# A change to a kernel

A Trainium2 kernel in Tile for eight cores. Each change is traced through the code before it is run; then its result is given, and at the end why.

## The inputs

From the reference program:

~~~python
D_MODEL = 1024
BATCH = 1
SEQ = 256
DEPTH = 2
GRID_W = 64
CTX_LEN = 256
N_MOD = 9
D_FF = 2816
NA_HEADS = 8
NA_HEAD_DIM = 64
NA_WIDTH = NA_HEADS * NA_HEAD_DIM
NA_KH = 8
NA_KW = 16
POOL_WINDOWS = (2, 4, 8, 16)
POOL_GROUPS = len(POOL_WINDOWS)
POOL_WIDTH = D_MODEL - NA_WIDTH
POOL_GROUP_DIM = POOL_WIDTH // POOL_GROUPS
EVEN_IN_WIDTH = 3 * NA_WIDTH + POOL_WIDTH
EVEN_MIX_WIDTH = NA_WIDTH + POOL_WIDTH
CONV_WIDTH = D_MODEL
CONV_K = 3
N_EVEN = (DEPTH + 1) // 2
N_ODD = DEPTH // 2
RMS_EPS = 1e-6
NEG_INF = -1e30
kernel_name = "hybrid_natten_pool_shortconv_dit"
_drawn_inputs = setup_float32
def setup_float32(seed: int = 0) -> dict:
    key = jax.random.key(0)
    ks = jax.random.split(key, 18)
    D = D_MODEL
    def nrm(k, shape, s):
        return jax.random.normal(k, shape, jnp.float32) * s
    return {
        "x": nrm(ks[0], (BATCH, SEQ, D), 1.0),
        "c": nrm(ks[1], (BATCH, D), 1.0),
        "ctx": nrm(ks[2], (BATCH, CTX_LEN, D), 1.0),
        "c_ctx": nrm(ks[3], (D,), 1.0),
        "mod_w": nrm(ks[4], (DEPTH, D, N_MOD * D), 0.5 * D ** -0.5),
        "mod_b": nrm(ks[5], (DEPTH, N_MOD * D), 0.01),
        "norm_g": 1.0 + nrm(ks[6], (DEPTH, 3, D), 0.02),
        "ffn_w13": nrm(ks[7], (DEPTH, 2, D, 2 * D_FF), D ** -0.5),
        "ffn_w2": nrm(ks[8], (DEPTH, 2, D_FF, D), D_FF ** -0.5),
        "even_w_in": nrm(ks[9], (N_EVEN, D, EVEN_IN_WIDTH), D ** -0.5),
        "even_w_out": nrm(ks[10], (N_EVEN, EVEN_MIX_WIDTH, D), EVEN_MIX_WIDTH ** -0.5),
        "na_rpb": nrm(ks[11], (N_EVEN, NA_HEADS, 2 * NA_KH - 1, 2 * NA_KW - 1), 0.1),
        "pool_w": nrm(ks[12], (N_EVEN, POOL_GROUPS, POOL_GROUP_DIM, POOL_GROUP_DIM), POOL_GROUP_DIM ** -0.5),
        "pool_scale": 1.0 + nrm(ks[13], (N_EVEN, POOL_WIDTH), 0.1),
        "conv_w_in": nrm(ks[14], (N_ODD, D, 3 * CONV_WIDTH), D ** -0.5),
        "conv_w": nrm(ks[15], (N_ODD, CONV_K, CONV_WIDTH), CONV_K ** -0.5),
        "conv_w_out": nrm(ks[16], (N_ODD, CONV_WIDTH, D), CONV_WIDTH ** -0.5),
        "final_g": 1.0 + nrm(ks[17], (D,), 0.02),
    }
def setup_float32(seed=0):
    import zlib
    import numpy as np
    out = dict(_drawn_inputs(seed))
    spreads = {}
    factors = {'mod_b': 3.06, 'norm_g': 3.816, 'na_rpb': 8.0, 'final_g': 2.892}
    for name, (base, spread) in spreads.items():
        noise = np.random.default_rng([zlib.crc32(name.encode()), seed]).standard_normal(out[name].shape)
        drawn = base * np.exp(spread * noise) if base else spread * noise
        out[name] = jnp.asarray(drawn.astype(out[name].dtype))
    for name, factor in factors.items():
        out[name] = (out[name] * factor).astype(out[name].dtype)
    return out
def setup_inputs():
    return {k: jnp.asarray(v).astype(jnp.bfloat16) for k, v in setup_float32(0).items()}
~~~

## The kernel

This version passes the check below. Parts that the changes do not touch are left out, as marked.

~~~python
import numpy as np
import ml_dtypes
from concourse import bass, mybir
BF = mybir.dt.bfloat16
F32 = mybir.dt.float32
FP = mybir.dt.float16
I32 = mybir.dt.int32
ACT = mybir.ActivationFunctionType
ALU = mybir.AluOpType
AX = mybir.AxisListType
ALL = ("core_a", "core_b", "hbm")
EPS = 1e-6
NEG = -1e30
HID = 352
RA, RB, RC = -3.334410949664985, 4.997395048512424, 0.37551865
MW = [128, 128, 96]
def input_shard_spec():
    return {
        "ffn_w2": (None, None, ALL, None),
        "na_rpb": (None, ALL, None, None),
        "pool_w": (None, ("core_a", "core_b"), "hbm", None),
        "pool_scale": (None, ("core_a", "core_b")),
        "conv_w": (None, None, ALL),
        "conv_w_out": (None, ALL, None),
    }
def _consts():
    ident = np.eye(128, dtype=np.float32)
    anti = ident[::-1]
    sel = np.zeros((128, 16), np.float32)
# ... lines 30 to 46 left out
    epsm = np.zeros((128, 128), np.float32)
    for p in range(4):
        epsm[p] = np.float32(ml_dtypes.bfloat16(left))
# ... lines 50 to 52 left out
def kernel(tc, ins, outs):
    nc = tc.nc
    out = outs[0]
    V, S, G, T, Q = nc.vector, nc.scalar, nc.gpsimd, nc.tensor, nc.sync
# ... lines 57 to 59 left out
    scr = nc.dram_tensor("rpb_scratch", [7, 128], BF)
# ... lines 61 to 66 left out
    ):
        rcv = [cm.tile([128, 1024], BF, name=f"rcv{i}") for i in range(8)]
        hnb = [cm.tile([128, 8, 8, 16], FP, name=f"hn{i}") for i in range(10)]
        mdr = [cm.tile([128, 24, 2], F32, name=f"mdr{i}") for i in range(6)]
        fin = [cm.tile([128, 1024], BF, name=f"fin{i}") for i in range(2)]
# ... lines 72 to 75 left out
        with tc.manual_schedule(engines=engines), tc.collective(replica_groups=groups, shared_outs=shared, sems=56) as cc:
            nsem = [0]
            def bcast(dst, src, **kw):
                sem = cc.sems[nsem[0]]
                nsem[0] += 1
                inc = cc.remote_dma_broadcast_einops(dst, src, remote_sem=sem, **kw)
                cc.wait_inc(sem, inc, acquire=[dst])
            def psum(tag, shape, dt=F32):
                return pp.tile(shape, dt, name="ps_" + tag, tag=tag)
            base = cm.tile([128, 656], BF, name="base")
            S.dma_start(out=base[:], in_=base_c[:])
            rowsA = wk.tile([16, 128], BF, name="rowsA", bufs=1)
# ... lines 88 to 92 left out
            xin = wk.tile([64, 1024], BF, name="xin", bufs=1)
# ... lines 94 to 97 left out
            rowsB = wk.tile([120, 128], BF, name="rowsB", bufs=1)
# ... lines 99 to 103 left out
            def load_mw(l, g):
                t = mwp.tile([128, 8, 384], BF, name="mw", tag="mw")
                v = ins["mod_w"][l].rearrange("(k p) n -> p k n", p=128)
                mwt[l, g] = t
                return [Q.dma_start(out=t[:], in_=v[:, :, bass.ds(pid * 384 + 3072 * g, 384)])]
            def after(inst, *loads):
                for load in loads:
                    for d in load():
                        tc.add_manual_dep(
                            d.ins, inst.ins.name,
                            mybir.DependencyInfo(mybir.DependencyClass.Sync, mybir.DependencyReason.DATA),
                            reason="load window")
            mw00 = mwp.tile([128, 8, 384], BF, name="mw", tag="mw")
# ... lines 117 to 119 left out
            def load_ffn(l, i):
                t = wp.tile([128, 8, 2 * HID], BF, name=f"w13_{l}{i}")
                v = ins["ffn_w13"][l, i].rearrange("(k p) n -> p k n", p=128)
                u = wp.tile([128, 3, 1024], BF, name=f"w2_{l}{i}")
                w = ins["ffn_w2"][l, i]
                w13t[l, i], w2t[l, i] = t, u
                return (
                    lambda: [Q.dma_start(out=t[:, :, 0:HID], in_=v[:, :, bass.ds(pid * HID, HID)])],
                    lambda: [Q.dma_start(out=t[:, :, HID:2 * HID], in_=v[:, :, bass.ds(pid * HID + 2816, HID)])],
                    lambda: [Q.dma_start(out=u[:, 0:2, :], in_=w[0:256].rearrange("(j p) n -> p j n", p=128)),
                             Q.dma_start(out=u[0:96, 2, :], in_=w[256:352])],
                )
            ldf = {(l, i): load_ffn(l, i) for l in range(2) for i in range(2)}
            ev = ins["even_w_in"][0].rearrange("(k p) n -> p k n", p=128)
            wkq = wp.tile([128, 8, 128], BF, name="wkq")
            wvu = wp.tile([128, 8, 128], BF, name="wvu")
            wcomb = wp.tile([128, 1024], BF, name="wcomb")
            wop = wp.tile([128, 1024], BF, name="wop")
            pq = Q.snap(pid // 2)
            pmat = wp.tile([128, 2, 256], BF, name="pmat")
            pw = wp.tile([64, 128], BF, name="pw")
            def load_kq():
                return [Q.dma_start(out=wkq[:, :, 0:64], in_=ev[:, :, bass.ds(pid * 64 + 512, 64)]),
                        Q.dma_start(out=wkq[:, :, 64:128], in_=ev[:, :, bass.ds(pid * 64, 64)])]
            def load_vu():
                return [Q.dma_start(out=wvu[:, :, 0:64], in_=ev[:, :, bass.ds(pid * 64 + 1024, 64)]),
                        Q.dma_start(out=wvu[:, :, 64:128], in_=ev[:, :, bass.ds(pid * 64 + 1536, 64)])]
            def load_eout():
                return [
                    Q.dma_start(out=pw[:], in_=ins["pool_w"][0, 0]),
                    Q.dma_start(out=wop[:], in_=ins["even_w_out"][0, bass.ds(pq * 128 + 512, 128), :]),
                    Q.dma_start(out=wcomb[0:64, :], in_=ins["even_w_out"][0, bass.ds(pid * 64, 64), :]),
                    Q.dma_start(out=pmat[:],
                                in_=pool_c[bass.ds(pq, 1), :, :].rearrange("o (j p) n -> p (o j) n", p=128)),
                ]
            wcv = wp.tile([128, 8, 3, 128], BF, name="wcv")
            cv = ins["conv_w_in"][0].rearrange("(k p) n -> p k n", p=128)
            wco = wp.tile([128, 1024], BF, name="wco")
            def load_cv(j):
                return lambda: [Q.dma_start(out=wcv[:, :, j, :], in_=cv[:, :, bass.ds(pid * 128 + 1024 * j, 128)])]
            def load_wco():
                return [Q.dma_start(out=wco[:], in_=ins["conv_w_out"][0])]
            ones = cm.tile([128, 128], BF, name="ones")
            V.memset(ones[:], 1.0 / 1024.0)
            one1 = cm.tile([128, 64], BF, name="one1")
            V.memset(one1[:], 1.0)
            pA = psum("m", [128, 16], BF)
            T.transpose(pA[:], rowsA[:], ident[0:16, 0:16])
            scf = cm.tile([128, 8, 2], F32, name="scf")
            S.activation(scf[:].rearrange("p k s -> p s k"), pA[:].rearrange("p (s k) -> p s k", s=2), ACT.Silu)
            sc = cm.tile([128, 8, 2, 2], BF, name="sc")
            V.tensor_copy(sc[:, :, 0, :], scf[:])
            V.tensor_tensor(sc[:, :, 1, :], scf[:], sc[:, :, 0, :], ALU.subtract)
            md = {}
            def warm(n):
                w = psum("w", [128, 512])
                for _ in range(n):
                    T.matmul(w[:], lhsT=ident, rhs=base[:, 0:512], start=True, stop=True)
            def mods(l, g):
                t = mwt[l, g]
                pm = psum("m", [128, 3, 2, 2])
                for j in range(3):
                    for k in range(8):
                        T.matmul(pm[:, j], lhsT=t[:, k, j * 128:(j + 1) * 128], rhs=sc[:, k],
                                 start=k == 0, stop=k == 7)
                pay = wk.tile([128, 3, 2], F32, name="mpay", tag="mpay")
                r = V.tensor_reduce(pay[:], pm[:].rearrange("p j h s -> p j s h"), AX.X, ALU.add)
                i = l * 3 + g
                bcast(mdr[i][:], pay[:], repeat="R p j s -> S p (R j) s")
                return r
            def mods_in(l, g):
                i = l * 3 + g
                m = cm.tile([128, 24, 2], F32, name=f"md{i}")
                bsrc = (colB if l == 0 else colC)[:, 24 * g:24 * g + 24]
                V.tensor_tensor(m[:], mdr[i][:], bsrc.unsqueeze(2).to_broadcast([128, 24, 2]), ALU.add)
                n = 2 if (l == 0 and g < 2) else 1
                gs = cm.tile([128, 2, 8], F32, name=f"gs{i}")
                for s in range(n):
                    V.scalar_tensor_tensor(gs[:, s, :], m[:, 8:16, s], 1.0, gcol(l, g), ALU.add, ALU.mult)
                gt = cm.tile([128, 2, 8], F32, name=f"gt{i}")
                for s in range(n):
                    V.tensor_scalar(gt[:, s, :], m[:, 16:24, s], 1.0 if g == 1 else 0.5, None, ALU.mult)
                md[l, g] = (gs, m, gt)
            def bk(ap):
                return ap.unsqueeze(2).to_broadcast([128, 8, 16])
            def rstd_sqrt(v, n, P=128):
                q = wk.tile([P, n], F32, name="nq", tag=f"nq{n}")
                S.activation(q[:], v, ACT.Sqrt, scale=RC * RC)
                r = wk.tile([P, n], F32, name="nr", tag=f"nr{n}")
                V.reciprocal(r[:], q[:])
                return r
            def rstd(v, n, P=128, mid=None):
                return rstd_b(*rstd_a(v, n, P), n, P, mid)
            def rstd_a(v, n, P=128):
                y = wk.tile([P, n], F32, name="ny", tag=f"ny{n}")
                V.tensor_scalar(y[:].bitcast(I32), v.bitcast(I32), -0.5, 1597463007.0, ALU.mult, ALU.add)
                a = wk.tile([P, n], F32, name="na", tag=f"na{n}")
                V.tensor_tensor(a[:], y[:], y[:], ALU.mult)
                h = wk.tile([P, n], F32, name="nb", tag=f"nb{n}")
                V.tensor_tensor(h[:], a[:], v, ALU.mult)
                return y, h
            def rstd_b(y, h, n, P=128, mid=None):
                q = wk.tile([P, n], F32, name="nq", tag=f"nq{n}")
                V.scalar_tensor_tensor(q[:], h[:], RA, h[:], ALU.add, ALU.mult)
                if mid:
                    mid()
                r = wk.tile([P, n], F32, name="nr", tag=f"nr{n}")
                V.scalar_tensor_tensor(r[:], q[:], RB, y[:], ALU.add, ALU.mult)
                return r
            nh = [0]
            nr = [0]
            def next_rcv():
                i = nr[0] % 8
                nr[0] += 1
                return rcv[i]
            def a2a(rc, ysb, lo=0, hi=1024):
                bcast(rc[:, lo:hi], ysb[:, lo:hi], rearrange="R (S t) d -> S (R t) d")
            class Chain:
                def __init__(self, rc, x_old, gate, name, tag):
                    self.rc, self.x_old, self.gate, self.name, self.tag = rc, x_old, gate, name, tag
                def res(self, norm=True):
                    self.res_a(norm)
                    self.res_b()
                def res_a(self, norm=True):
                    ss = psum(self.tag, [128, 256])
                    ps, self.st = ss[:, 0:128].rearrange("p (k t) -> p k t", k=8), ss[:, 128:144]
                    for k in range(8):
                        T.matmul(ps[:, k, :], lhsT=self.rc[:, k * 128:(k + 1) * 128], rhs=sel, start=True, stop=True)
                    if norm:
                        T.matmul(self.st, lhsT=epsm, rhs=one1[:, 0:16], start=True, stop=False)
                    self.t1 = wk.tile([128, 8, 16], F32, name="t1", tag="t1")
                    V.tensor_tensor(self.t1[:], ps, bk(self.gate), ALU.mult)
                def res_b(self):
                    xn = cm.tile([128, 8, 16], F32, name=self.name)
                    V.tensor_tensor(xn[:], self.t1[:], self.x_old, ALU.add)
                    sq = wk.tile([128, 8, 16], BF, name="sq", tag="sq")
                    S.activation(sq[:], xn[:], ACT.Square)
                    self.x, self.sq = xn, sq
                def scale(self, gcols):
                    self.xg = wk.tile([128, 8, 16], F32, name="xg", tag="xg")
                    V.tensor_tensor(self.xg[:], self.x[:], bk(gcols), ALU.mult)
                def stat(self):
                    for k in range(8):
                        T.matmul(self.st, lhsT=ones[:], rhs=self.sq[:, k, :], start=False, stop=k == 7)
                def norm_a(self):
                    self.yh = rstd_a(self.st, 16)
                def norm_b(self, shift):
                    return self.modulate(rstd_b(*self.yh, 16), shift)
                def norm(self, shift, root=False):
                    self.stat()
                    return self.modulate((rstd_sqrt if root else rstd)(self.st, 16), shift)
                def modulate(self, r, shift):
                    xr = wk.tile([128, 8, 16], F32, name="xr", tag="xr")
                    V.tensor_tensor(xr[:], self.xg[:], r[:].unsqueeze(1).to_broadcast([128, 8, 16]), ALU.mult)
                    self.z = wk.tile([128, 8, 16], FP, name="z", tag="z", bufs=4)
                    return V.tensor_tensor(self.z[:], xr[:], bk(shift), ALU.add)
                def send(self):
                    return send_hn(self.z[:])
            def send_hn(z):
                i = nh[0] % 10
                nh[0] += 1
                bcast(hnb[i][:], z, repeat="R p k t -> S p R k t")
                return hnb[i]
            def evict_y(y0, y1):
                ysb = wk.tile([128, 1024], BF, name="ysb", tag="ysb", bufs=3)
                rc = next_rcv()
                S.copy(ysb[:, 0:512], y0[:])
                a2a(rc, ysb, 0, 512)
                e = V.tensor_copy(ysb[:, 512:1024], y1[:])
                a2a(rc, ysb, 512, 1024)
                return e, rc
            def ffn(hn, l, i, fill, split=True):
                w13, w2 = w13t[l, i], w2t[l, i]
                def at(n):
                    for f in fill.get(n, ()):
                        f()
                hs = []
                rc = next_rcv()
                for m in range(3):
                    mp = MW[m]
                    ps = psum(f"ab{m}", [128, 2, 128])
                    for ab in range(2):
                        for k in range(8):
                            T.matmul(ps[0:mp, ab, :], lhsT=w13[:, k, ab * HID + m * 128:ab * HID + m * 128 + mp],
                                     rhs=hn[:, :, k, :], start=k == 0, stop=k == 7)
                        if ab == 0:
                            at(2 * m)
                    at(("p", m))
                    sa = wk.tile([128, 128], F32, name="sa", tag=f"sa{m}")
                    si = S.activation(sa[0:mp, :], ps[0:mp, 0, :], ACT.Silu)
                    if m == 0 and "early" in fill:
                        after(si, *fill["early"])
                    h = wk.tile([128, 128], BF, name="h", tag=f"h{m}")
                    V.tensor_tensor(h[0:mp, :], sa[0:mp, :], ps[0:mp, 1, :], ALU.mult)
                    hs.append(h)
                    at(2 * m + 1)
                ysb = wk.tile([128, 1024], BF, name="ysb", tag="ysb", bufs=3)
                for n in range(2):
                    y = psum(f"y{n}", [128, 512])
                    for m in range(3):
                        mp = MW[m]
                        T.matmul(y[:], lhsT=hs[m][0:mp, :], rhs=w2[0:mp, m, n * 512:(n + 1) * 512],
                                 start=m == 0, stop=m == 2)
                        at(6 + 3 * n + m)
                    e = S.copy(ysb[:, n * 512:(n + 1) * 512], y[:])
                    if split:
                        a2a(rc, ysb, n * 512, (n + 1) * 512)
                if "evict" in fill:
                    after(e, *fill["evict"])
                if not split:
                    a2a(rc, ysb)
                return rc
            pX = psum("y0", [128, 8, 64], BF)
            for k in range(8):
                T.transpose(pX[:, k, :], xin[:, k * 128:(k + 1) * 128], ident[0:64, 0:64])
            sq4 = wk.tile([128, 4, 8, 16], BF, name="sq4", bufs=1)
            S.activation(sq4[:].rearrange("p c k t -> p k c t"), pX[:].rearrange("p k (c t) -> p k c t", c=4), ACT.Square)
            xr4 = cm.tile([128, 4, 8, 16], F32, name="xr4")
            V.tensor_copy(xr4[:].rearrange("p c k t -> p k c t"), pX[:].rearrange("p k (c t) -> p k c t", c=4))
            rowsC = wk.tile([84, 128], BF, name="rowsC", bufs=1)
# ... lines 340 to 343 left out
            rrow = wk.tile([7, 128], BF, name="rrow", bufs=1)
# ... lines 345 to 353 left out
            def mod_block(pm, j):
                for k in range(8):
                    i = T.matmul(pm, lhsT=mw00[:, k, j * 128:(j + 1) * 128], rhs=sc[:, k], start=k == 0, stop=k == 7)
                return i
# ... lines 358 to 360 left out
            pay = wk.tile([128, 3, 2], F32, name="mpay", tag="mpay")
            def pay0():
                V.tensor_reduce(pay[:, 0:2], pm[:, 0:2].rearrange("p j h s -> p j s h"), AX.X, ALU.add)
                bcast(mdr[0][:, 0:16], pay[:, 0:2], repeat="R p j s -> S p (R j) s")
                after(mmi, ldf[0, 0][1])
# ... lines 366 to 368 left out
            colB = cm.tile([128, 120], F32, name="colB")
            V.tensor_copy(colB[:, 0:72], pB[:, 0:72])
            V.tensor_scalar(colB[:, 72:120], pB[:, 72:120], RC, None, ALU.mult)
            xn4 = wk.tile([128, 4, 8, 16], F32, name="xn4", bufs=1)
            def norm4(c2):
                V.tensor_tensor(xn4[:, 2 * c2:2 * c2 + 2], xr4[:, 2 * c2:2 * c2 + 2],
                                r4[:, 32 * c2:32 * c2 + 32].rearrange("p (c t) -> p c t", c=2).unsqueeze(2)
                                .to_broadcast([128, 2, 8, 16]), ALU.mult)
            norm4(1)
            warm(10)
            hn0 = [None] * 4
            m = cm.tile([128, 24, 2], F32, name="md0")
            V.tensor_tensor(m[:, 0:16], mdr[0][:, 0:16], colB[:, 0:16].unsqueeze(2).to_broadcast([128, 16, 2]), ALU.add)
            gs = cm.tile([128, 2, 8], F32, name="gs0")
            for s in (1, 0):
                V.scalar_tensor_tensor(gs[:, s, :], m[:, 8:16, s], 1.0, gcol(0, 0), ALU.add, ALU.mult)
            for c4 in (2, 3, 0, 1):
                s = c4 // 2
                xg = wk.tile([128, 8, 16], F32, name="xg", tag="xg")
                V.tensor_tensor(xg[:], xn4[:, c4], bk(gs[:, s, :]), ALU.mult)
                z = wk.tile([128, 8, 16], FP, name="z", tag="z", bufs=4)
# ... lines 390 to 396 left out
            gt = cm.tile([128, 2, 8], F32, name="gt0")
            md[0, 0] = (gs, m, gt)
            def gate_pay():
                mod_block(pm[:, 2], 2)
                V.tensor_reduce(pay[:, 2:3], pm[:, 2:3].rearrange("p j h s -> p j s h"), AX.X, ALU.add)
                bcast(mdr[0][:, 16:24], pay[:, 2:3], repeat="R p j s -> S p (R j) s")
            def gate0():
                V.tensor_tensor(m[:, 16:24], mdr[0][:, 16:24],
                                colB[:, 16:24].unsqueeze(2).to_broadcast([128, 8, 2]), ALU.add)
                V.tensor_scalar(gt[:].rearrange("p s k -> p k s"), m[:, 16:24], 0.5, None, ALU.mult)
            xres = [xr4[:, c4] for c4 in range(4)]
            braw = wk.tile([128, 2, 4, 64], BF, name="braw", bufs=1)
# ... lines 409 to 412 left out
            colC = cm.tile([128, 84], F32, name="colC")
            fg = colC[:, 76:84]
            bias = cm.tile([128, 2, 256], BF, name="bias")
            def small_in():
                pC = psum("w", [128, 84], BF)
                T.transpose(pC[:], rowsC[:], ident[0:84, 0:84])
                V.tensor_copy(colC[:, 0:76], pC[:, 0:76])
                V.tensor_scalar(colC[:, 76:84], pC[:, 76:84], RC, None, ALU.mult)
            def bias_in():
                for i in range(2):
                    V.tensor_tensor(bias[:, i, :], braw[:, i].rearrange("p a b -> p (a b)"), maskc, ALU.add)
            ch = [None] * 4
            hn1 = [None] * 4
            def R(c):
                return lambda: ch[c].res()
            def X(c, lg):
                return lambda: ch[c].scale(md[lg][0][:, c // 2, :])
            def N(c, lg, *loads, root=False):
                return lambda: after(ch[c].norm(md[lg][1][:, 0:8, c // 2], root), *loads)
            def start_chain(c, rc, lg, tag):
                ch[c] = Chain(rc, xres[c], md[lg][2][:, c // 2, :], f"{tag}_{c}", "sm"[c % 2])
            fw = {}
            def fold0():
                pP = psum("w", [128, 64], BF)
                T.transpose(pP[:], pw[:], ident[0:64, 0:64])
                fw["t"] = wk.tile([128, 64], BF, name="pwT", bufs=1)
                V.tensor_scalar(fw["t"][:], pP[:], colC[:, 75:76], None, ALU.mult)
            def fold1(n):
                def f():
                    pW = psum("w", [128, 512])
                    T.matmul(pW[64:128, :], lhsT=fw["t"][:], rhs=wop[:, n * 512:(n + 1) * 512], start=True, stop=True)
                    S.copy(wcomb[64:128, n * 512:(n + 1) * 512], pW[64:128, :])
                return f
            lm = lambda l, g: (lambda: load_mw(l, g))
            L1 = (0, 1)
            def S3():
                hn1[3] = ch[3].send()
            rc = ffn(hn0[2], 0, 0, {"evict": [lm(0, 1), load_kq, load_vu], 8: [small_in]}, False)
            start_chain(2, rc, (0, 0), "x1")
            rc = ffn(hn0[3], 0, 0, {1: [gate_pay], 5: [gate0, R(2)], "evict": [load_eout]}, False)
            start_chain(3, rc, (0, 0), "x1")
            mods(0, 1)
            rc = ffn(hn0[0], 0, 0, {3: [bias_in], 5: [R(3), lambda: mods_in(0, 1), X(2, L1)], 6: [N(2, L1)],
                                    "evict": [lm(0, 2), ldf[0, 1][0]]}, False)
            start_chain(0, rc, (0, 0), "x1")
            hn1[2] = ch[2].send()
            rc = ffn(hn0[1], 0, 0, {0: [X(3, L1), N(3, L1)], 1: [S3, fold0], 4: [R(0)],
                                    5: [X(0, L1), fold1(0)], 8: [fold1(1)], 7: [N(0, L1)],
                                    "evict": [ldf[0, 1][1]]})
            start_chain(1, rc, (0, 0), "x1")
            hn1[0] = ch[0].send()
            kc = cm.tile([64, 4, 128], FP, name="kc")
            vc = cm.tile([128, 4, 64], FP, name="vc")
            qc = cm.tile([64, 2, 128], FP, name="qc")
            uc = cm.tile([128, 2, 64], FP, name="uc")
            order4 = (2, 3, 0, 1)
            def proj_k(c, tag):
                ps = psum(tag, [64, 128])
                for k in range(8):
                    T.matmul(ps[:], lhsT=wkq[:, k, 0:64], rhs=hn1[c][:, :, k, :], start=k == 0, stop=k == 7)
                S.copy(kc[:, c, :], ps[:])
            def proj_q(c, tag):
                ps = psum(tag, [64, 128])
                for k in range(8):
                    T.matmul(ps[:], lhsT=wkq[:, k, 64:128], rhs=hn1[c][:, :, k, :], start=k == 0, stop=k == 7)
                S.mul(qc[:, c, :], ps[:], 0.125)
            identh = cm.tile([128, 128], FP, name="identh")
            V.tensor_copy(identh[:], ident)
            vut = {}
            def proj_vu(c, tag, out=True):
                ps = psum(tag, [128, 128])
                n = 128 if c < 2 else 64
                for k in range(8):
                    T.matmul(ps[0:n, :], lhsT=wvu[:, k, 0:n], rhs=hn1[c][:, :, k, :], start=k == 0, stop=k == 7)
                vut[c] = wk.tile([128, 128], FP, name="vut", tag="vut")
                if out:
                    V.tensor_copy(vut[c][0:n], ps[0:n])
                return ps
            def trans_vu(c, tag):
                n = 128 if c < 2 else 64
                pv = psum(tag, [128, 128], FP)
                T.transpose(pv[:, 0:n], vut[c][0:n], identh[0:n, 0:n])
                if c < 2:
                    V.tensor_copy(uc[:, c, :], pv[:, 64:128])
                V.tensor_copy(vc[:, c, :], pv[:, 0:64])
            proj_k(2, "ab0")
            S.preload_act_table(ACT.Sqrt)
            proj_vu(2, "ab1")
            proj_k(3, "ab2")
            proj_vu(3, "m")
            R(1)()
            X(1, L1)()
            trans_vu(2, "w")
            sps = [psum(f"y{i}", [128, 512]) for i in range(2)]
            N(1, L1, ldf[0, 1][2], lm(1, 0), ldf[1, 0][0], root=True)()
            S.preload_act_table(ACT.Exp)
            hn1[1] = ch[1].send()
            trans_vu(3, "w")
            proj_q(0, "ab1")
            proj_k(0, "ab0")
            proj_vu(0, "ab2")
            mods(0, 2)
            T.matmul(sps[0][:, 256:512], lhsT=qc[:, 0, :], rhs=kc[:, 2:4].rearrange("p c t -> p (c t)"),
                     start=True, stop=True)
            T.matmul(sps[0][:, 0:128], lhsT=anti, rhs=bias[:, 0, 0:128], start=True, stop=False)
            T.matmul(sps[0][:, 0:128], lhsT=qc[:, 0, :], rhs=kc[:, 0, :], start=False, stop=True)
            trans_vu(0, "w")
            nms = wk.tile([128, 3], F32, name="nms", bufs=1)
# ... lines 521 to 531 left out
            mix = cm.tile([128, 256], BF, name="mix")
            pes, dgs, pts = [], [], []
            for i in range(2):
                nm = wk.tile([128, 1], F32, name="nm", tag="nm")
# ... lines 536 to 540 left out
                pe = wk.tile([128, 512], FP, name="pe", tag="pe")
                sm = wk.tile([128, 1], F32, name="sm", tag="sm")
# ... lines 543 to 548 left out
            def recip(i):
                rs = wk.tile([128, 1], F32, name="rs", tag="rs")
                V.reciprocal(rs[:], pes[i][1][:])
                dg = wk.tile([128, 128], FP, name="dg", tag="dg")
                V.tensor_scalar(dg[:], ident, rs[:], None, ALU.mult)
                dgs.append(dg)
            def probs(i):
                pt = [psum(t, [128, 2, 128]) for t in (("m", "ab0"), ("ab2", "ab1"))[i]]
                for j in range(4):
                    T.matmul(pt[j // 2][:, j % 2, :], lhsT=pes[i][0][:, j * 128:(j + 1) * 128], rhs=dgs[i][:],
                             start=True, stop=True)
                p = wk.tile([128, 4, 128], FP, name="pts", tag="pts")
                S.copy(p[:, 2:4], pt[1][:])
                pts.append(p)
                return lambda: V.tensor_copy(p[:, 0:2], pt[0][:])
            def attend(i):
                po = psum(("y0", "s")[i], [128, 128])
                for j in (2, 3, 0, 1):
                    T.matmul(po[0:64, :], lhsT=vc[:, j, :], rhs=pts[i][:, j, :], start=j == 2, stop=j == 1)
                V.tensor_copy(mix[0:64, i * 128:(i + 1) * 128], po[0:64, :])
# ... lines 569 to 581 left out
            for i in range(2):
                ys = []
                if i == 1:
                    attend(1)
                for n in range(2):
                    y = psum(("m", "ab0", "y0", "y1")[2 * i + n], [128, 512])
                    T.matmul(y[:], lhsT=mix[:, i * 128:(i + 1) * 128], rhs=wcomb[:, n * 512:(n + 1) * 512],
                             start=True, stop=True)
                    ys.append(y)
                xres[i] = ch[i].x[:]
                e, rc = evict_y(*ys)
                start_chain(i, rc, L1, "x2")
            after(e, ldf[1, 0][1])
            S.preload_act_table(ACT.Sqrt)
            mods_in(0, 2)
            warm(2)
            L = (0, 2)
            hn = [None, None]
            late = {}
            def N1(lg, *loads, root=False):
                def f():
                    N(1, lg, *loads, root=root)()
                    hn[1] = ch[1].send()
                late["f"] = f
            def chains(L, fill, nw, l0, l1):
                R(0)()
                X(0, L)()
                fill()
                N(0, L, *l0, root=True)()
                S.preload_act_table(ACT.Silu)
                hn[0] = ch[0].send()
                R(1)()
                X(1, L)()
                warm(nw)
                N1(L, *l1)
            chains(L, lambda: mods(1, 0), 10, [ldf[1, 0][2]], [lm(1, 1)])
            def S0():
                hn[0] = ch[0].send()
            def ffn_stage(l, i, lg, nx, fa, fb, ea, eb):
                rc = ffn(hn[0], l, i, {**fa, "evict": ea})
                for c in range(2):
                    xres[c] = ch[c].x[:]
                start_chain(0, rc, lg, f"x{l}{i}")
                rc = ffn(hn[1], l, i, {0: [lambda: mods_in(*nx)], 2: [R(0), X(0, nx)], 4: [lambda: ch[0].stat()],
                                       ("p", 2): [lambda: ch[0].norm_a()],
                                       5: [lambda: ch[0].norm_b(md[nx][1][:, 0:8, 0])], 6: [S0], "evict": eb})
                start_chain(1, rc, lg, f"x{l}{i}")
            ffn_stage(0, 1, (0, 2), (1, 0), {0: [late["f"]]}, None,
                      [load_cv(1), load_cv(2), load_cv(0)], [ldf[1, 1][0]])
            mods(1, 1)
            warm(3)
            N1((1, 0), load_wco)
            ffn_stage(1, 0, (1, 0), (1, 1), {0: [R(1), X(1, (1, 0))], 2: [late["f"]]}, None,
                      [lm(1, 2), ldf[1, 1][1]], [ldf[1, 1][2]])
            S.preload_act_table(ACT.Sqrt)
            warm(7)
            R(1)()
            X(1, (1, 1))()
            N1((1, 1), root=True)
            for c in range(2):
                xres[c] = ch[c].x[:]
            zp = cm.tile([128, 258], F32, name="zp")
            V.memset(zp[:, 0:1], 0.0)
            V.memset(zp[:, 257:258], 0.0)
            pj = [psum(f"ab{j}", [128, 2, 128]) for j in range(3)]
            cgs = cm.tile([128, 2, 128], F32, name="cgs")
            tap = lambda j: colC[:, 72 + j:73 + j]
            cb = [cm.tile([128, 128], F32, name=f"cb{c}") for c in range(2)]
            def conv_in(c, js):
                for j in js:
                    for k in range(8):
                        T.matmul(pj[j][:, c, :], lhsT=wcv[:, k, j, :], rhs=hn[c][:, :, k, :],
                                 start=k == 0, stop=k == 7)
            def conv_z(c):
                S.copy(cgs[:, c], pj[1][:, c])
                V.tensor_tensor(zp[:, 1 + 128 * c:129 + 128 * c], cgs[:, c], pj[2][:, c], ALU.mult)
            def conv_ab(c):
                a = wk.tile([128, 128], F32, name="ca", tag="ca")
                S.mul(a[:], zp[:, 128 * c:128 * c + 128], tap(0))
                V.scalar_tensor_tensor(cb[c][:], zp[:, 128 * c + 1:128 * c + 129], tap(1), a[:], ALU.mult, ALU.add)
            def conv_de(c, lo, hi):
                V.scalar_tensor_tensor(cd[c][:, lo:hi], zp[:, 128 * c + 2 + lo:128 * c + 2 + hi], tap(2), cb[c][:, lo:hi],
                                       ALU.mult, ALU.add)
                V.tensor_tensor(ce[c][:, lo:hi], cd[c][:, lo:hi], pj[0][:, c, lo:hi], ALU.mult)
            def conv_out(c):
                ys = []
                for n in range(2):
                    y = psum(f"y{n}", [128, 512])
                    T.matmul(y[:], lhsT=ce[c][:], rhs=wco[:, n * 512:(n + 1) * 512], start=True, stop=True)
                    ys.append(y)
                return ys
            late["f"]()
# ... lines 674 to 676 left out
            cd = [cm.tile([128, 128], F32, name=f"cd{c}") for c in range(2)]
            ce = [cm.tile([128, 128], BF, name=f"ce{c}") for c in range(2)]
            conv_de(0, 0, 127)
            mods(1, 2)
            warm(1)
            conv_in(1, (1, 2))
            conv_z(1)
            conv_in(1, (0,))
# ... lines 685 to 687 left out
            conv_ab(1)
            mods_in(1, 2)
            conv_de(1, 0, 128)
            warm(4)
            R(0)()
            ys = conv_out(1)
            L = (1, 2)
            X(0, L)()
            N(0, L, root=True)()
            hn[0] = ch[0].send()
            ysb = wk.tile([128, 1024], BF, name="ysb", tag="ysb", bufs=3)
            rc = next_rcv()
            for n in range(2):
                S.copy(ysb[:, 512 * n:512 * n + 512], ys[n][:])
                a2a(rc, ysb, 512 * n, 512 * n + 512)
            S.preload_act_table(ACT.Silu)
            start_chain(1, rc, (1, 1), "x5")
            warm(9)
            N1(L)
            for c in range(2):
                xres[c] = ch[c].x[:] if c == 0 else None
            def final(c):
                xb = wk.tile([128, 8, 16], BF, name="xb", tag="xb")
                V.tensor_tensor(xb[:], ch[c].x[:], bk(fg), ALU.mult)
                st = psum("w", [16, 1])
                T.matmul(st[:], lhsT=epsm[:, 0:16], rhs=one1[:, 0:1], start=True, stop=False)
                for k in range(8):
                    T.matmul(st[:], lhsT=ch[c].sq[:, k, :], rhs=ones[:, 0:1], start=False, stop=k == 7)
                pf = [psum(t, [16, 4, 128], BF) for t in ("m", "ab0")]
                for k in range(8):
                    T.transpose(pf[k // 4][:, k % 4, :], xb[:, k, :], ident)
                r = (rstd_sqrt if c else rstd)(st[:], 1, 16)
                pay = wk.tile([16, 1024], BF, name="fpay", tag="fpay")
                S.mul(pay[:, 0:512], pf[0][:].rearrange("t k p -> t (k p)"), r[:])
                V.tensor_scalar(pay[:, 512:1024], pf[1][:].rearrange("t k p -> t (k p)"), r[:], None, ALU.mult)
                return pay
            def gather(c, pay):
                for lo in ((512, 0) if c else (0,)):
                    hi = lo + (512 if c else 1024)
                    bcast(fin[c][:, lo:hi], pay[:, lo:hi], repeat="R t d -> S (R t) d")
                for lo in ((512, 0) if c else (0,)):
                    hi = lo + (512 if c else 1024)
                    Q.dma_start(out=out[0, 128 * c:128 * c + 128, lo:hi], in_=fin[c][:, lo:hi])
            pays = [None, None]
            def final0():
                pays[0] = final(0)
            rc = ffn(hn[0], 1, 1, {0: [R(1), X(1, L)], 2: [late["f"]]})
            xres[1] = ch[1].x[:]
            start_chain(0, rc, (1, 2), "x6")
            rc = ffn(hn[1], 1, 1, {3: [lambda: ch[0].res(False)]})
            start_chain(1, rc, (1, 2), "x6")
            final0()
            gather(0, pays[0])
            S.preload_act_table(ACT.Sqrt)
            warm(6)
            ch[1].res(False)
            gather(1, final(1))
~~~

## The check

Each version is built for the chip and then run in the instruction-level simulator with its race detector on. The run must end, and the outputs must be finite and agree with the reference within bounds. A version can fail by a data race, a semaphore race, a deadlock, NaN or inf, wrong values, a read of memory that it has not written, or a refusal by the build. The simulator fills memory that was never written with NaN and refuses most reads of bytes that still belong to an earlier tile. Tile gives a tile its slot at its first write; tiles of one tag take their slots in the order in which the code first writes them, while other ready work may be reordered; a deadlock over slots is found when the kernel is built. The race detector takes semaphore waits and drains, with what follows from them, as order. Queue order serves between TensorE's matmuls and transposes, except in the row-tile case below; on another engine it does not order a compute instruction's write after an earlier compute instruction's read, whatever the distance. It also counts as data races, when nothing orders them, two engines on one PSUM bank and 32-partition quadrant, reads included; two matmuls from different row tiles of one tiling mode into one bank and quadrant; and two Pool instructions in which different Q7 cores both read or both write the same 16 partitions, the cores being counted from each operand's start partition. A wait on an engine's compute instruction covers its earlier compute instructions. Most reads of SBUF or PSUM bytes last written under another tensor's name are refused, padding included.

## Change 1, to the kernel above

~~~diff
--- before.py
+++ after.py
@@ -133,7 +133,7 @@
             ev = ins["even_w_in"][0].rearrange("(k p) n -> p k n", p=128)
             wkq = wp.tile([128, 8, 128], BF, name="wkq")
             wvu = wp.tile([128, 8, 128], BF, name="wvu")
-            wcomb = wp.tile([128, 1024], BF, name="wcomb")
+            wcomb = wp.tile([64, 1024], BF, name="wcomb")
             wop = wp.tile([128, 1024], BF, name="wop")
             pq = Q.snap(pid // 2)
             pmat = wp.tile([128, 2, 256], BF, name="pmat")
@@ -163,6 +163,11 @@
             V.memset(ones[:], 1.0 / 1024.0)
             one1 = cm.tile([128, 64], BF, name="one1")
             V.memset(one1[:], 1.0)
+            identf = cm.tile([128, 128], F32, name="identf")
+            V.tensor_copy(identf[:], ident)
+            identh = cm.tile([128, 128], FP, name="identh")
+            V.tensor_copy(identh[:], ident)
+            rowsel = cm.tile([8, 8, 128], FP, name="rowsel")
             pA = psum("m", [128, 16], BF)
             T.transpose(pA[:], rowsA[:], ident[0:16, 0:16])
             scf = cm.tile([128, 8, 2], F32, name="scf")
@@ -171,8 +176,8 @@
             V.tensor_copy(sc[:, :, 0, :], scf[:])
             V.tensor_tensor(sc[:, :, 1, :], scf[:], sc[:, :, 0, :], ALU.subtract)
             md = {}
-            def warm(n):
-                w = psum("w", [128, 512])
+            def warm(n, tag="ab2"):
+                w = psum(tag, [128, 512])
                 for _ in range(n):
                     T.matmul(w[:], lhsT=ident, rhs=base[:, 0:512], start=True, stop=True)
             def mods(l, g):
@@ -237,9 +242,27 @@
             class Chain:
                 def __init__(self, rc, x_old, gate, name, tag):
                     self.rc, self.x_old, self.gate, self.name, self.tag = rc, x_old, gate, name, tag
-                def res(self, norm=True):
-                    self.res_a(norm)
-                    self.res_b()
+                def res(self, keep=True, norm=True):
+                    if self.gate is not None:
+                        self.res_a()
+                        self.res_b()
+                        return
+                    self.ps = psum(self.tag, [128, 8, 16])
+                    T.matmul(self.ps[:].rearrange("p k t -> p (k t)"), lhsT=identf[:],
+                             rhs=self.x_old.rearrange("p k t -> p (k t)"), start=True, stop=False)
+                    if norm:
+                        st = psum("w", [128, 16])
+                        self.st = st[:]
+                        T.matmul(self.st, lhsT=epsm, rhs=one1[:, 0:16], start=True, stop=False)
+                    for k in range(8):
+                        T.matmul(self.ps[:, k, :], lhsT=self.rc[:, k * 128:(k + 1) * 128], rhs=sel, start=False, stop=k == 7)
+                    sq = wk.tile([128, 8, 16], BF, name="sq", tag="sq")
+                    S.activation(sq[:], self.ps[:], ACT.Square)
+                    self.sq = sq
+                    if keep:
+                        xn = cm.tile([128, 8, 16], F32, name=self.name)
+                        V.tensor_copy(xn[:], self.ps[:])
+                        self.x = xn
                 def res_a(self, norm=True):
                     ss = psum(self.tag, [128, 256])
                     ps, self.st = ss[:, 0:128].rearrange("p (k t) -> p k t", k=8), ss[:, 128:144]
@@ -257,7 +280,7 @@
                     self.x, self.sq = xn, sq
                 def scale(self, gcols):
                     self.xg = wk.tile([128, 8, 16], F32, name="xg", tag="xg")
-                    V.tensor_tensor(self.xg[:], self.x[:], bk(gcols), ALU.mult)
+                    V.tensor_tensor(self.xg[:], self.x[:] if self.gate is not None else self.ps[:], bk(gcols), ALU.mult)
                 def stat(self):
                     for k in range(8):
                         T.matmul(self.st, lhsT=ones[:], rhs=self.sq[:, k, :], start=False, stop=k == 7)
@@ -280,6 +303,21 @@
                 nh[0] += 1
                 bcast(hnb[i][:], z, repeat="R p k t -> S p R k t")
                 return hnb[i]
+            grows = {}
+            def gate_row(l, g):
+                g16 = wk.tile([128, 8], FP, name="g16", tag="g16")
+                V.tensor_copy(g16[:], md[l, g][2][:, 0, :])
+                pT = psum("w", [8, 128], FP)
+                T.transpose(pT[:], g16[:], identh[:])
+                gT = wk.tile([8, 128], FP, name="gT", tag="gT")
+                V.tensor_copy(gT[:], pT[:])
+                grow = wk.tile([128, 1024], FP, name="grow", tag="grow")
+                for h in range(2):
+                    pG = psum("w", [128, 512])
+                    for j in range(4):
+                        T.matmul(pG[:, 128 * j:128 * j + 128], lhsT=rowsel[:, 4 * h + j, :], rhs=gT[:], start=True, stop=True)
+                    S.copy(grow[:, 512 * h:512 * h + 512], pG[:])
+                grows[l, g] = grow
             def evict_y(y0, y1):
                 ysb = wk.tile([128, 1024], BF, name="ysb", tag="ysb", bufs=3)
                 rc = next_rcv()
@@ -288,7 +326,7 @@
                 e = V.tensor_copy(ysb[:, 512:1024], y1[:])
                 a2a(rc, ysb, 512, 1024)
                 return e, rc
-            def ffn(hn, l, i, fill, split=True):
+            def ffn(hn, l, i, fill, split=True, gated=True):
                 w13, w2 = w13t[l, i], w2t[l, i]
                 def at(n):
                     for f in fill.get(n, ()):
@@ -321,7 +359,11 @@
                         T.matmul(y[:], lhsT=hs[m][0:mp, :], rhs=w2[0:mp, m, n * 512:(n + 1) * 512],
                                  start=m == 0, stop=m == 2)
                         at(6 + 3 * n + m)
-                    e = S.copy(ysb[:, n * 512:(n + 1) * 512], y[:])
+                    if gated:
+                        e = V.tensor_tensor(ysb[:, n * 512:(n + 1) * 512], y[:], grows[l, 2 * i][:, n * 512:(n + 1) * 512],
+                                            ALU.mult)
+                    else:
+                        e = S.copy(ysb[:, n * 512:(n + 1) * 512], y[:])
                     if split:
                         a2a(rc, ysb, n * 512, (n + 1) * 512)
                 if "evict" in fill:
@@ -375,6 +417,7 @@
                                 r4[:, 32 * c2:32 * c2 + 32].rearrange("p (c t) -> p c t", c=2).unsqueeze(2)
                                 .to_broadcast([128, 2, 8, 16]), ALU.mult)
             norm4(1)
+            V.tensor_copy(rowsel[:], ident[0:8, 0:8].unsqueeze(2).to_broadcast([8, 8, 128]))
             warm(10)
             hn0 = [None] * 4
             m = cm.tile([128, 24, 2], F32, name="md0")
@@ -429,9 +472,10 @@
                 return lambda: ch[c].scale(md[lg][0][:, c // 2, :])
             def N(c, lg, *loads, root=False):
                 return lambda: after(ch[c].norm(md[lg][1][:, 0:8, c // 2], root), *loads)
-            def start_chain(c, rc, lg, tag):
-                ch[c] = Chain(rc, xres[c], md[lg][2][:, c // 2, :], f"{tag}_{c}", "sm"[c % 2])
+            def start_chain(c, rc, lg, tag, gated=True):
+                ch[c] = Chain(rc, xres[c], None if gated else md[lg][2][:, c // 2, :], f"{tag}_{c}", "sm"[c % 2])
             fw = {}
+            wcombg = wp.tile([128, 1024], FP, name="wcombg")
             def fold0():
                 pP = psum("w", [128, 64], BF)
                 T.transpose(pP[:], pw[:], ident[0:64, 0:64])
@@ -441,22 +485,23 @@
                 def f():
                     pW = psum("w", [128, 512])
                     T.matmul(pW[64:128, :], lhsT=fw["t"][:], rhs=wop[:, n * 512:(n + 1) * 512], start=True, stop=True)
-                    S.copy(wcomb[64:128, n * 512:(n + 1) * 512], pW[64:128, :])
+                    V.tensor_tensor(wcombg[64:128, n * 512:(n + 1) * 512], pW[64:128, :],
+                                    grows[0, 1][64:128, n * 512:(n + 1) * 512], ALU.mult)
                 return f
             lm = lambda l, g: (lambda: load_mw(l, g))
             L1 = (0, 1)
             def S3():
                 hn1[3] = ch[3].send()
-            rc = ffn(hn0[2], 0, 0, {"evict": [lm(0, 1), load_kq, load_vu], 8: [small_in]}, False)
-            start_chain(2, rc, (0, 0), "x1")
-            rc = ffn(hn0[3], 0, 0, {1: [gate_pay], 5: [gate0, R(2)], "evict": [load_eout]}, False)
-            start_chain(3, rc, (0, 0), "x1")
+            rc = ffn(hn0[2], 0, 0, {"evict": [lm(0, 1), load_kq, load_vu], 8: [small_in]}, False, False)
+            start_chain(2, rc, (0, 0), "x1", False)
+            rc = ffn(hn0[3], 0, 0, {1: [gate_pay], 5: [gate0, R(2)], "evict": [load_eout]}, False, False)
+            start_chain(3, rc, (0, 0), "x1", False)
             mods(0, 1)
-            rc = ffn(hn0[0], 0, 0, {3: [bias_in], 5: [R(3), lambda: mods_in(0, 1), X(2, L1)], 6: [N(2, L1)],
-                                    "evict": [lm(0, 2), ldf[0, 1][0]]}, False)
-            start_chain(0, rc, (0, 0), "x1")
+            rc = ffn(hn0[0], 0, 0, {1: [lambda: gate_row(0, 0)], 3: [bias_in], 5: [R(3), lambda: mods_in(0, 1), X(2, L1)], 6: [N(2, L1)],
+                                    "evict": [lm(0, 2), ldf[0, 1][0]]}, False, False)
+            start_chain(0, rc, (0, 0), "x1", False)
             hn1[2] = ch[2].send()
-            rc = ffn(hn0[1], 0, 0, {0: [X(3, L1), N(3, L1)], 1: [S3, fold0], 4: [R(0)],
+            rc = ffn(hn0[1], 0, 0, {0: [X(3, L1), N(3, L1)], 1: [S3, fold0], 2: [lambda: gate_row(0, 1)], 4: [R(0)],
                                     5: [X(0, L1), fold1(0)], 8: [fold1(1)], 7: [N(0, L1)],
                                     "evict": [ldf[0, 1][1]]})
             start_chain(1, rc, (0, 0), "x1")
@@ -476,9 +521,8 @@
                 for k in range(8):
                     T.matmul(ps[:], lhsT=wkq[:, k, 64:128], rhs=hn1[c][:, :, k, :], start=k == 0, stop=k == 7)
                 S.mul(qc[:, c, :], ps[:], 0.125)
-            identh = cm.tile([128, 128], FP, name="identh")
-            V.tensor_copy(identh[:], ident)
             vut = {}
+            V.tensor_tensor(wcombg[0:64, :], wcomb[0:64, :], grows[0, 1][0:64, :], ALU.mult)
             def proj_vu(c, tag, out=True):
                 ps = psum(tag, [128, 128])
                 n = 128 if c < 2 else 64
@@ -502,12 +546,12 @@
             proj_vu(3, "m")
             R(1)()
             X(1, L1)()
-            trans_vu(2, "w")
+            trans_vu(2, "ab0")
             sps = [psum(f"y{i}", [128, 512]) for i in range(2)]
             N(1, L1, ldf[0, 1][2], lm(1, 0), ldf[1, 0][0], root=True)()
             S.preload_act_table(ACT.Exp)
             hn1[1] = ch[1].send()
-            trans_vu(3, "w")
+            trans_vu(3, "ab2")
             proj_q(0, "ab1")
             proj_k(0, "ab0")
             proj_vu(0, "ab2")
@@ -585,7 +629,7 @@
                     attend(1)
                 for n in range(2):
                     y = psum(("m", "ab0", "y0", "y1")[2 * i + n], [128, 512])
-                    T.matmul(y[:], lhsT=mix[:, i * 128:(i + 1) * 128], rhs=wcomb[:, n * 512:(n + 1) * 512],
+                    T.matmul(y[:], lhsT=mix[:, i * 128:(i + 1) * 128], rhs=wcombg[:, n * 512:(n + 1) * 512],
                              start=True, stop=True)
                     ys.append(y)
                 xres[i] = ch[i].x[:]
@@ -603,18 +647,19 @@
                     N(1, lg, *loads, root=root)()
                     hn[1] = ch[1].send()
                 late["f"] = f
-            def chains(L, fill, nw, l0, l1):
+            def chains(L, fill, fill1, nw, l0, l1):
                 R(0)()
                 X(0, L)()
                 fill()
                 N(0, L, *l0, root=True)()
                 S.preload_act_table(ACT.Silu)
                 hn[0] = ch[0].send()
+                fill1()
                 R(1)()
                 X(1, L)()
                 warm(nw)
                 N1(L, *l1)
-            chains(L, lambda: mods(1, 0), 10, [ldf[1, 0][2]], [lm(1, 1)])
+            chains(L, lambda: mods(1, 0), lambda: gate_row(0, 2), 5, [ldf[1, 0][2]], [lm(1, 1)])
             def S0():
                 hn[0] = ch[0].send()
             def ffn_stage(l, i, lg, nx, fa, fb, ea, eb):
@@ -629,12 +674,14 @@
             ffn_stage(0, 1, (0, 2), (1, 0), {0: [late["f"]]}, None,
                       [load_cv(1), load_cv(2), load_cv(0)], [ldf[1, 1][0]])
             mods(1, 1)
-            warm(3)
+            gate_row(1, 0)
+            warm(1)
             N1((1, 0), load_wco)
             ffn_stage(1, 0, (1, 0), (1, 1), {0: [R(1), X(1, (1, 0))], 2: [late["f"]]}, None,
                       [lm(1, 2), ldf[1, 1][1]], [ldf[1, 1][2]])
             S.preload_act_table(ACT.Sqrt)
-            warm(7)
+            gate_row(1, 1)
+            warm(4)
             R(1)()
             X(1, (1, 1))()
             N1((1, 1), root=True)
@@ -667,7 +714,7 @@
                 ys = []
                 for n in range(2):
                     y = psum(f"y{n}", [128, 512])
-                    T.matmul(y[:], lhsT=ce[c][:], rhs=wco[:, n * 512:(n + 1) * 512], start=True, stop=True)
+                    T.matmul(y[:], lhsT=ce[c][:], rhs=wcog[:, n * 512:(n + 1) * 512], start=True, stop=True)
                     ys.append(y)
                 return ys
             late["f"]()
@@ -678,7 +725,9 @@
             ce = [cm.tile([128, 128], BF, name=f"ce{c}") for c in range(2)]
             conv_de(0, 0, 127)
             mods(1, 2)
-            warm(1)
+            wcog = wp.tile([128, 1024], FP, name="wcog")
+            V.tensor_tensor(wcog[:], wco[:], grows[1, 1][:], ALU.mult)
+            warm(1, "y1")
             conv_in(1, (1, 2))
             conv_z(1)
             conv_in(1, (0,))
@@ -688,13 +737,14 @@
             conv_ab(1)
             mods_in(1, 2)
             conv_de(1, 0, 128)
-            warm(4)
+            warm(2, "s")
             R(0)()
             ys = conv_out(1)
             L = (1, 2)
             X(0, L)()
             N(0, L, root=True)()
             hn[0] = ch[0].send()
+            gate_row(1, 2)
             ysb = wk.tile([128, 1024], BF, name="ysb", tag="ysb", bufs=3)
             rc = next_rcv()
             for n in range(2):
@@ -702,18 +752,18 @@
                 a2a(rc, ysb, 512 * n, 512 * n + 512)
             S.preload_act_table(ACT.Silu)
             start_chain(1, rc, (1, 1), "x5")
-            warm(9)
+            warm(5)
             N1(L)
             for c in range(2):
                 xres[c] = ch[c].x[:] if c == 0 else None
             def final(c):
                 xb = wk.tile([128, 8, 16], BF, name="xb", tag="xb")
-                V.tensor_tensor(xb[:], ch[c].x[:], bk(fg), ALU.mult)
+                V.tensor_tensor(xb[:], ch[c].ps[:], bk(fg), ALU.mult)
                 st = psum("w", [16, 1])
                 T.matmul(st[:], lhsT=epsm[:, 0:16], rhs=one1[:, 0:1], start=True, stop=False)
                 for k in range(8):
                     T.matmul(st[:], lhsT=ch[c].sq[:, k, :], rhs=ones[:, 0:1], start=False, stop=k == 7)
-                pf = [psum(t, [16, 4, 128], BF) for t in ("m", "ab0")]
+                pf = [psum(t, [16, 4, 128], BF) for t in ("ab1", "ab0")]
                 for k in range(8):
                     T.transpose(pf[k // 4][:, k % 4, :], xb[:, k, :], ident)
                 r = (rstd_sqrt if c else rstd)(st[:], 1, 16)
@@ -734,11 +784,11 @@
             rc = ffn(hn[0], 1, 1, {0: [R(1), X(1, L)], 2: [late["f"]]})
             xres[1] = ch[1].x[:]
             start_chain(0, rc, (1, 2), "x6")
-            rc = ffn(hn[1], 1, 1, {3: [lambda: ch[0].res(False)]})
+            rc = ffn(hn[1], 1, 1, {3: [lambda: ch[0].res(False, False)]})
             start_chain(1, rc, (1, 2), "x6")
             final0()
             gather(0, pays[0])
             S.preload_act_table(ACT.Sqrt)
-            warm(6)
-            ch[1].res(False)
+            warm(3)
+            ch[1].res(False, False)
             gather(1, final(1))
~~~

### Trace

1. Hunks in order.
- `wcomb` shrinks to [64, 1024].
- New `identf` (F32), `identh` (moved earlier) and `rowsel` [8, 8, 128] in `cm`.
- `warm` defaults to tag "ab2" in place of "w".
- `Chain.res` gains a path for `gate is None`: an F32 identity matmul of `x_old`, then eight `sel` matmuls into one PSUM tile, with `st` in tag "w".
- `scale` and `final` read `self.ps`.
- `gate_row` builds `grow` [128, 1024] FP through three "w" tiles.
- `ffn` multiplies by `grows[l, 2 * i]` on eviction.
- `start_chain` passes gate None by default; the first three FFN calls stay ungated.
- `wcombg` and `wcog` (FP) hold gated output weights.
- Tags move: `trans_vu` to "ab0"/"ab2", `warm` to "y1"/"s", `pf` to "ab1".

2. Does `grow` hold the right values? `rowsel[q, r, :]` is `ident[q, r]`, so the matmul with `rowsel[:, r, :]` gives out[m, n] = gT[r, n] on all 128 partitions. `gT[k, p]` is gate[p, k]. Block 4h+j lands at columns 128(4h+j): h=0, j=0 gives 0; h=0, j=3 gives 384; h=1, j=3 gives 512+384=896. Feature k*128+p is also how `res` reads `rc[:, k * 128:(k + 1) * 128]`. The four matmuls each use start=True in one bank; the Trainium skill's PSUM page says that clears bits, not data, and nothing accumulates here. Values are right.

3. Operand legality in `gate_row`. The transpose takes FP [128, 8] with FP `identh` to an FP [8, 128] tile, an even packed row, unit step. The matmul has K=8, all operands at partition 0, so a single row tile. `rowsel` is written after `norm4(1)`, before the first `gate_row(0, 0)` in the third FFN. `gt` slot s=0 is written for every (l, g), since n is at least 1, and `gate0` writes both.

4. The new residual. The first matmul writes `ps` columns 0..127 with start=True; then k=0, 3, 7 add on columns 0..15, 48..63, 112..127 with start=False, all 128 partitions. Every bit is set, so each adds. `st` has its own bank, so its start=True cannot disturb `ps`. lhsT and rhs are both F32 in the first, both BF in the others. `x_old` for c=1 is `xr4[:, 1]`, a contiguous 128 elements, so the "(k t)" merge is possible. Gate arithmetic: x_old + sum(gate*y) equals the old form up to rounding: bf16 of the payload, whose relative size is unchanged, and FP of the gate and of the gated weights.

5. Which chains are gated, and is each payload gated exactly once? Chunks 2, 3, 0 of the first FFN: `ffn(..., False, False)` with `start_chain(..., False)`; the gate is applied in `res_a`. Chunk 1: gated FFN, default chain. x2: `wcombg` carries grows[0,1]. FFN (0,1) uses grows[0,2]; (1,0) uses grows[1,0]; x5 uses `wcog` with grows[1,1]; (1,1) uses grows[1,2]. All match. Chunks 0 and 1 are s=0, which `gate_row` picks.

6. Is each `grow` written before use? (0,0): third FFN, read at the fourth's eviction. (0,1): fill 2 of the fourth, read by `fold1` at fills 5 and 8 and by the 0:64 product. (0,2): `fill1` in `chains`. (1,0): after `mods(1, 1)`. (1,1): before `warm(4)`. (1,2): before the last FFNs. (0,0) and (0,1) overlap, so the "grow" tag needs two slots. The pool's default is in a left-out line, but "pes" and "pts" keep two `wk` tiles live without their own bufs, so it is likely at least two. With two, (0,2) takes (0,0)'s slot after eviction, (1,0) takes (0,1)'s after the attention weights, (1,1) takes (0,2)'s, (1,2) takes (1,0)'s. Each last reader comes earlier in code.

7. Can tag "w" deadlock? `st` lives from `res` to the rstd. Does any other "w" tile come between in code?
- x1 chunk 1: R(1), X, `trans_vu(2, "ab0")`, N. The old "w" would have blocked there; it was moved. `trans_vu(0, "w")` comes after.
- `chains`: R(0), `mods` ("m"), N(0), then `gate_row`; R(1), warm on "ab2", then `late["f"]` in the next FFN. No "w" between.
- `ffn_stage`: R(0) at 2, `stat` at 4, `norm_a` at ("p", 2); no "w".
- `gate_row(1, 0)` precedes R(1) at fill 0, late at 2. `gate_row(1, 1)` precedes R(1); late runs before `conv_in(1, ...)`.
- Conv tail: R(0), `conv_out`, N(0), then `gate_row(1, 2)`.
None blocks.

8. Does "ab2" for `warm` collide? `pj[2]` is "ab2" during the convolution; the two warms there go to "y1" and "s". "s" is free before `R(0)`, and `y1` is taken by `conv_out` only later. `warm(5)` after it comes past `conv_z(1)`, the last reader of `pj[2]`. The early `pm` must outlive the first FFN, which takes ab0 to ab2, y0 and y1 and uses "w" in `small_in`, so it is not on "ab2". Left-out spans (674-676, 685-687, 569-581) might call `warm`; that cannot be seen.

9. Does "m" or "s" now stay live too long? `ps` must survive to X, Square and the copy. For x1 chunk 1, `mods(0, 2)` on "m" comes after X(1). In `chains`, `mods(1, 0)` on "m" precedes R(1). At the end, ch[0].ps is "s" until `xb` reads it; ch[1].ps is "m", and `pf` left "m" for "ab1", which matters, since `final(1)` reads ps.

10. Bank conflicts: `ps` is read by ScalarE (Square) and VectorE (copy, scale). These are one tile, and same-bank accesses by two engines within a tensor are serialised by dependency tracking. `gate_row` has `S.copy` on pG only.

11. VectorE operands: `scale` and `final` take one PSUM input and one SBUF; the eviction takes `y` and `grows`. `fold1` has both SBUF operands starting at 64. `wcombg` rows 0:64 and 64:128 are both written before the matmul; BF against FP operands already occurs with `wkq` and FP `hn1`. `wcomb` [64] is written whole by `load_eout` and read 0:64.

12. Names and attributes: `res(False, False)` sets `ps` and `sq` only; `final` uses exactly those. `self.x` exists for every `xres` read, as those chains keep. `e` becomes a VectorE instruction; `after` only needs its `.ins`. Space grows by about 10 KiB; the visible large tiles come nowhere near 208 KiB.

13. Weighing: no fault found. The riskiest access is `st` in "w" across `trans_vu`, closed by `trans_vu(2, "ab0")`; the residual doubt is unseen lines using "ab2" or "w". The forecast is a pass.

Verdict before the run: it passes the check (chance of passing: 80 in 100).

### Result

The version passed the check.

## Why change 1 passed

A near version deadlocked:

~~~text
concourse.bass_interp.DeadlockException: Deadlock detected!
Tile ps_ab2_1946 (needed by I-1947, InstMatmult from kernel.py::182) is waiting for a slot of tag 'ab2' of pool 'ps' (bufs=1); all of that tag's slots are held by ps_ab2_1858.
If the tiles on a line above must be live at the same time, raise bufs= for their tag or give some of them another tag.
Core 0, ins I-1948, InstMatmult from kernel.py::700 deadlocked waiting for instruction I-1947, InstMatmult from kernel.py::182 to start in instruction I-1948
Core 0, ins I-1949, InstMatmult from kernel.py::700 deadlocked waiting for instruction I-1948, InstMatmult from kernel.py::700 to start in instruction I-1949
[cut]
~~~

From that version to this one:

~~~diff
--- before.py
+++ after.py
@@ -177,6 +177,6 @@
             V.tensor_tensor(sc[:, :, 1, :], scf[:], sc[:, :, 0, :], ALU.subtract)
             md = {}
-            def warm(n):
-                w = psum("ab2", [128, 512])
+            def warm(n, tag="ab2"):
+                w = psum(tag, [128, 512])
                 for _ in range(n):
                     T.matmul(w[:], lhsT=ident, rhs=base[:, 0:512], start=True, stop=True)
@@ -728,5 +728,5 @@
             wcog = wp.tile([128, 1024], FP, name="wcog")
             V.tensor_tensor(wcog[:], wco[:], grows[1, 1][:], ALU.mult)
-            warm(1)
+            warm(1, "y1")
             conv_in(1, (1, 2))
             conv_z(1)
@@ -738,5 +738,5 @@
             mods_in(1, 2)
             conv_de(1, 0, 128)
-            warm(4)
+            warm(2, "s")
             R(0)()
             ys = conv_out(1)
~~~

The riskiest spot is the filler matmul between `conv_de(0, 0, 127)` and `conv_in(1, (1, 2))`. Tag "ab2" has one slot (`bufs=1` in the message), and `pj = [psum(f"ab{j}", [128, 2, 128]) for j in range(3)]` puts `pj[2]` there. That tile is still needed: `conv_in(1, (1, 2))` writes its second half and `conv_z(1)` reads it, both after the filler.

This version sends the filler elsewhere with `warm(1, "y1")`. "y1" is next claimed by printed code in `conv_out(1)`, and the filler tile has no reader, so it is freed once its matmul ends. The other call that differs, `warm(2, "s")`, comes after `conv_z(1)` and is not the one in the message.

The near version had `w = psum("ab2", [128, 512])` and plain `warm(1)`. Its message fits: I-1947, the one filler matmul (kernel.py::182), wants a slot held by ps_ab2_1858. That is `pj[2]`, the only "ab2" tile in the printed code that is accessed both before and after the filler. I-1948 and I-1949 come from kernel.py::700, which by the diff's line numbers is the matmul in `conv_in`; I-1948 waits for I-1947 to start and I-1949 waits for I-1948. The slot is released only after `conv_z(1)`, which needs those matmuls, so the wait is a cycle.

The deciding rule comes from the message: a tag's tile waits while all its slots are held. The written order that `tc.manual_schedule(engines=engines)` fixes for TensorE closes the cycle. Before the change `warm` used "w", which kept it off `pj[2]`.

On a chip. No chip run of this version is shown, and a pass in the simulator leaves that open.

The trace in hindsight. The forecast was right. Step 8 decided it: it placed `pj[2]` on "ab2" through the convolution and saw that the filler there goes to another tag; the near run confirms that this is where "ab2" blocks. It did not spell out the cycle through `conv_z(1)`. Step 9 gives a false reason for one tag: `pf` did not have to leave "m" because `final(1)` reads `ps`. There `xb` is the last reader of `ps`, and the transposes that write `pf` need `xb`, so "m" would be free for them; in `final(0)` the `ps` of `ch[1]` is not yet written.

Step 6's slot count for "grow" rested on a left-out pool line, and step 8's view of `pm` and of the left-out spans was inference. The pass settles that no deadlock, unwritten read or space refusal arises there. Step 12's "nowhere near 208 KiB" was not shown: the `rcv`, `hnb`, `w13` and `w2` tiles alone take 104 KiB per partition.

To carry over. When a filler or helper is moved to another PSUM tag with one slot, check at each call whether a tile of that tag still has accesses later in the code; if those accesses queue behind the helper on TensorE, it deadlocks.
